# A change to a kernel

A Trainium2 kernel in raw Bass. Each change is traced through the code before it is run; then its result is given, and at the end why.

## The inputs

From the reference program:

~~~python
D_MODEL = 1024
BATCH = 1
SEQ = 512
DEPTH = 2
HEAD_DIM = 64
MLA_HEADS = 8
MLA_NOPE = 64
MLA_ROPE = 32
MLA_V = 64
MLA_Q_LORA = 384
MLA_KV_LORA = 256
ROPE_THETA = 10000.0
MOBA_HEADS = 8
MOBA_BLOCK = 256
MOBA_TOPK = 3
MOBA_QCHUNK = 32
SB_HEADS = 16
Q_BLOCK = 128
NUM_BUCKETS = 32
MAX_DISTANCE = 128
RMS_EPS = 1e-6
D_FF = -(-8 * D_MODEL // (3 * 256)) * 256
N_EVEN = (DEPTH + 1) // 2
N_ODD = DEPTH // 2
AB_IN = MLA_Q_LORA + MLA_KV_LORA + MLA_ROPE + 3 * MOBA_HEADS * HEAD_DIM
AB_OUT = MLA_HEADS * MLA_V + MOBA_HEADS * HEAD_DIM
SB_WIDTH = SB_HEADS * HEAD_DIM
kernel_name = 'hybrid_mla_moba_stickbreaking'
_drawn_inputs = setup_inputs
def setup_inputs(seed: int = 0) -> dict:
    key = jax.random.key(seed)
    ks = jax.random.split(key, 17)
    def nrm(k, shape, fan_in):
        return jax.random.normal(k, shape, jnp.float32) * (fan_in ** -0.5)
    def gain(k, shape):
        return 1.0 + 0.05 * jax.random.normal(k, shape, jnp.float32)
    return {
        'x': jax.random.normal(ks[0], (BATCH, SEQ, D_MODEL), jnp.float32),
        'mix_pre_g': gain(ks[1], (DEPTH, D_MODEL)),
        'mix_post_g': gain(ks[2], (DEPTH, D_MODEL)),
        'ffn_pre_g': gain(ks[3], (DEPTH, D_MODEL)),
        'ffn_post_g': gain(ks[4], (DEPTH, D_MODEL)),
        'ab_w_in': nrm(ks[5], (N_EVEN, D_MODEL, AB_IN), D_MODEL),
        'mla_q_norm_g': gain(ks[6], (N_EVEN, MLA_Q_LORA)),
        'mla_w_uq': nrm(ks[7], (N_EVEN, MLA_Q_LORA, MLA_HEADS * (MLA_NOPE + MLA_ROPE)), MLA_Q_LORA),
        'mla_kv_norm_g': gain(ks[8], (N_EVEN, MLA_KV_LORA)),
        'mla_w_ukv': nrm(ks[9], (N_EVEN, MLA_KV_LORA, MLA_HEADS * (MLA_NOPE + MLA_V)), MLA_KV_LORA),
        'ab_w_out': nrm(ks[10], (N_EVEN, AB_OUT, D_MODEL), AB_OUT),
        'rel_bias': 0.5 * jax.random.normal(ks[11], (NUM_BUCKETS, MOBA_HEADS), jnp.float32),
        'sb_w_qkv': nrm(ks[12], (N_ODD, D_MODEL, 3 * SB_WIDTH), D_MODEL),
        'sb_w_out': nrm(ks[13], (N_ODD, SB_WIDTH, D_MODEL), SB_WIDTH),
        'ffn_w_gate_up': nrm(ks[14], (DEPTH, D_MODEL, 2 * D_FF), D_MODEL),
        'ffn_w_down': nrm(ks[15], (DEPTH, D_FF, D_MODEL), D_FF),
    }
def setup_inputs(seed=0):
    import zlib
    import numpy as np
    out = dict(_drawn_inputs(seed))
    spreads = {}
    factors = {}
    for name, (base, spread) in spreads.items():
        noise = np.random.default_rng([zlib.crc32(name.encode()), seed]).standard_normal(out[name].shape)
        drawn = base * np.exp(spread * noise) if base else spread * noise
        out[name] = jnp.asarray(drawn.astype(out[name].dtype))
    for name, factor in factors.items():
        out[name] = (out[name] * factor).astype(out[name].dtype)
    return out
~~~

## The kernel

This version passes the check below. Parts that the changes do not touch are left out, as marked.

~~~python
import math
from contextlib import ExitStack
import numpy as np
import concourse.bass as bass
from concourse import mybir
F32 = mybir.dt.float32
F32R = mybir.dt.float32r
BF16 = mybir.dt.bfloat16
ALU = mybir.AluOpType
ACT = mybir.ActivationFunctionType
P = 128
T = 512
TT = T // P
D = 1024
KD = D // P
FF = 2816
KF = FF // P
EPS = 1e-6
NEG = -1e30
HD = 64
ROPE = 32
QL, KVL = 384, 256
KQ, KKV = QL // P, KVL // P
MLA_QH = HD + ROPE
MLA_SCALE = float(MLA_QH) ** -0.5
SCALE = float(HD) ** -0.5
THETA = 10000.0
NBUCKET, MAXDIST = 32, 128
# ... lines 29 to 32 left out
ROW_AT = {3: 0, 2: 512, 0: 896, 1: 1024}
COL_AT = {0: 0, 1: 512, 3: 896, 2: 1024}
CW = 1280
NSLOT = 3
AHEAD = 2
CH_IN = 0
# ... lines 39 to 49 left out
G_MIX_PRE, G_MIX_POST, G_FFN_PRE, G_FFN_POST, G_Q, G_KV, G_ROWS = 0, 16, 32, 48, 64, 67, 69
def rope_tables():
    half = ROPE // 2
# ... lines 53 to 56 left out
def bucket_onehot():
# ... lines 58 to 62 left out
    hot = (bucket[None, :] == np.arange(NBUCKET + 1)[:, None]) & (rel >= 0)[None, :]
    hot[NBUCKET] = rel < 0
    return hot.astype(np.float32)
class Chunk:
    def __init__(self, c0, i=0, per=0):
        assert per % NSLOT == 0
        self.c0, self.i, self.per = c0, i, per
        self.slot = c0 % NSLOT
        self.turn = c0 // NSLOT + i * (per // NSLOT)
        self.n = c0 + i * per
    def later(self, k):
        return Chunk(self.c0 + k, self.i, self.per)
# ... lines 75 to 86 left out
def bass_hybrid_two_layers(nc, x, mix_pre_g, mix_post_g, ffn_pre_g, ffn_post_g, ab_w_in,
                           mla_q_norm_g, mla_w_uq, mla_kv_norm_g, mla_w_ukv, ab_w_out, rel_bias,
                           sb_w_qkv, sb_w_out, ffn_w_gate_up, ffn_w_down, out):
    onehot_d = nc.inline_tensor(bucket_onehot(), name="bucket_onehot").ap()
# ... lines 91 to 113 left out
    with ctx:
        def sem(name):
            return ctx.enter_context(nc.semaphore(name))
        def sb(stack, name, shape, dt=F32):
            return stack.enter_context(nc.sbuf_tensor(name, shape, dt))
        hT = sb(ctx, "residual", [P, KD, T])
        with ExitStack() as s:
            h_tok = sb(s, "h_tokens", [P, KD, T])
        uh = sb(ctx, "u_hi", [P, KD, T], F32R)
        with ExitStack() as s:
            F = sb(s, "block_out", [P, KD, T])
        ul = sb(ctx, "u_lo", [P, KD, T], F32R)
        raw = sb(ctx, "w_raw", [P, NSLOT, 1024])
        wh = sb(ctx, "w_hi", [P, NSLOT, 1024], F32R)
        wl = sb(ctx, "w_lo", [P, NSLOT, 1024], F32R)
# ... lines 129 to 135 left out
        gains = sb(ctx, "gains", [P, G_ROWS])
# ... lines 137 to 144 left out
        ssx = sb(ctx, "ssx", [P, TT])
        eps_t = sb(ctx, "eps", [P, 1])
        with ExitStack() as at0:
# ... lines 148 to 158 left out
            with ExitStack() as s:
                xt = sb(s, "x_tokens", [P, TT, D])
                junk = sb(s, "x_squares", [P, D])
                graw = sb(s, "gain_rows", [G_ROWS, P])
            with ExitStack() as s:
                sb(s, "below_x", [P, TT * D + D + P])
                hot = sb(s, "onehot", [NBUCKET + 1, 640])
                rb = sb(s, "rel_bias_rows", [NBUCKET + 1, 8])
# ... lines 167 to 184 left out
        with ExitStack() as s:
            hidh = sb(s, "hidden_hi", [P, KF, T], F32R)
            hidl = sb(s, "hidden_lo", [P, KF, T], F32R)
# ... lines 188 to 200 left out
        ps = ctx.enter_context(nc.psum_tensor("banks", [P, 8, T], F32))
        def bank(b):
            return ps[:, b, :]
        def banks(b):
            return ps[:, b:b + 3, :].rearrange("p b n -> p (b n)")
        SC, PT, O_BANK, P_BANK = banks(0), banks(3), 6, 7
# ... lines 207 to 209 left out
        raw_in = [sem(f"raw_in{n}") for n in range(NSLOT)]
        ukv_in = [sem(f"ukv_in{n}") for n in range(2)]
        w_hi, w_lo, w_used = sem("w_hi_done"), sem("w_lo_done"), sem("w_used")
# ... lines 213 to 215 left out
        x_in = [sem(f"x_in{n}") for n in range(TT)]
        gains_in, tables_in, bias_in_sbuf = sem("gains_in"), sem("tables_in"), sem("bias_tables_in")
        gains_tr, gains_ready = sem("gains_transposed"), sem("gains_ready")
        x_tr, h_ready = sem("x_transposed"), sem("h_copied")
        uh_ready, u_ready = sem("u_hi_ready"), sem("u_ready")
        ssx_ready = sem("x_square_sums")
        sq_last = sem("last_squares")
        st_sum, st_rms, st_rinv = sem("stat_sums"), sem("stat_rms"), sem("stat_rinv")
        st_diag, st_bc, st_r = sem("stat_diag"), sem("stat_spread"), sem("stat_r_ready")
# ... lines 225 to 227 left out
        brow_mm, brow_sb, brow_out = sem("bias_rows_mm"), sem("bias_rows_sbuf"), sem("bias_rows_dram")
# ... lines 229 to 240 left out
        hid_hi, hid_lo = sem("hidden_hi_done"), sem("hidden_lo_done")
# ... lines 242 to 247 left out
        ht_mm, ht_even, ht_odd = sem("h_transposed"), sem("h_even_banks"), sem("h_odd_banks")
        gain_in, y_mm, y_ss, y_rms = sem("gain_rows_in"), sem("y_product"), sem("y_square_sums"), sem("y_rms")
        y_rinv, y_scaled = sem("y_rms_inverted"), sem("y_scaled")
        y_even, y_odd, y_out = sem("y_even_half"), sem("y_odd_half"), sem("y_out")
        EXP_SET, SQRT_SET, EXP_LN_SET, SILU_SET = 0, 3, 6, 18
        def load_functions(act, n):
            act.add_instruction(mybir.InstLoadActFuncSet(name=nc.get_next_instruction_name(), act_func_set_id=n,
                                                         engine=mybir.EngineType.Activation))
        def load(sp, c, src, kt, cols, stride=None):
            if c.c0 >= NSLOT:
                sp.wait_ge(w_lo, c.n - NSLOT + 1)
            stride = stride or cols
            dst = raw[:, c.slot, 0:kt * stride].rearrange("p (k n) -> p k n", k=kt)[:, :, 0:cols]
            sp.dma_start(dst, src.rearrange("(k p) n -> p k n", p=P)).then_inc(raw_in[c.slot], 16)
        def ukv(c):
            p, j = (c - CH_MLA) // 2, (c - CH_MLA) % 2
            return (ukv_in[p % 2], 48 * (p // 2 + 1)) if 0 <= p < MLA_PAIRS and j == 1 else None
# ... lines 265 to 270 left out
        def split_hi(act, c, also=None):
            if c.c0 >= CH_END:
                return
            if also:
                act.wait_ge(*also)
            act.wait_ge(raw_in[c.slot], 16 * (c.turn + 1))
            if c.c0 >= NSLOT:
                act.wait_ge(w_used, c.n - NSLOT + 1)
            w = width(c.c0)
            act.activation(wh[:, c.slot, 0:w], raw[:, c.slot, 0:w], ACT.Copy).then_inc(w_hi, 1)
        def split_lo(dve, c):
            if c.c0 >= CH_END:
                return
            dve.wait_ge(w_hi, c.n + 1)
            w = width(c.c0)
            dve.tensor_tensor(wl[:, c.slot, 0:w], raw[:, c.slot, 0:w], wh[:, c.slot, 0:w].bitcast(F32),
                              ALU.subtract).then_inc(w_lo, 1)
        def mm3(o, lh, ll, rh, rl, start, stop):
            nc.tensor.matmul(o, lh, rh, start=start, stop=False, skip_group_check=True)
            nc.tensor.matmul(o, lh, rl, start=False, stop=False, skip_group_check=True)
            return nc.tensor.matmul(o, ll, rh, start=False, stop=stop, skip_group_check=True)
        def project(pe, o, c, kt, stride, at, m, xh, xl, first=0, total=None, x_ready=None):
            total = total or kt
            for k in range(kt):
                if x_ready:
                    pe.wait_ge(x_ready[0], x_ready[1] + k + 1)
                s = slice(k * stride + at, k * stride + at + m)
                last = mm3(o, wh[:, c.slot, s], wl[:, c.slot, s], xh[:, first + k, :], xl[:, first + k, :],
                           start=(first + k == 0), stop=(first + k == total - 1))
            return last
        def stat_pe(pe, k, b, adds, last=None):
            pe.wait_ge(sq_added, adds)
            for t in range(TT):
                mm = nc.tensor.matmul(bank(b)[:, t:t + 1], acc[:, t * P:(t + 1) * P], ones[:, 0:1],
                                      start=(t == 0), stop=last is None, skip_group_check=True)
            if last is not None:
                pe.wait_ge(sq_last, last)
                for t in range(TT):
                    mm = nc.tensor.matmul(bank(b)[:, t:t + 1], sqt[:, t * P:(t + 1) * P], ones[:, 0:1],
                                          start=False, stop=True, skip_group_check=True)
            mm.then_inc(st_sum, 1)
# ... lines 312 to 315 left out
        def stat_act(act, k, b, width):
            if k:
                act.wait_ge(st_sum, k)
            else:
                act.wait_ge(ssx_ready, TT)
            act.activation(rms[:, :], bank(b)[:, 0:TT] if k else ssx[:, :], ACT.Sqrt, bias=eps_t[:, 0:1],
                           scale=1.0 / width).then_inc(st_rms, 1)
# ... lines 323 to 333 left out
        def stat_copy_dve(dve, k, b, dst):
            dve.wait_ge(st_bc, k + 1)
            nc.vector.tensor_copy(dst[:, :], bank(b)).then_inc(st_r, 1)
        def square(act, src, n, k):
            if n == 0:
                if k > 1:
                    act.wait_ge(st_sum, k - 1)
                act.activation(acc[:, :], src, ACT.Square).then_inc(sq_ready, 1)
            else:
                if AD0[k] + n > 1:
                    act.wait_ge(sq_added, AD0[k] + n - 1)
                act.activation(sqt[:, :], src, ACT.Square).then_inc(sq_ready, 1)
# ... lines 346 to 350 left out
        def square_h(act, n, k):
# ... lines 352 to 358 left out
            act.activation(dst, hT[:, n, :], ACT.Square).then_inc(sq_ready, 1)
# ... lines 360 to 369 left out
        def f_pe(pe, chunks, fn, n, operands, f0, b):
            if not (f0 == 0 and n is not None and isinstance(n, int) and n < 2):
                pe.wait_ge(f_read, fn * KD + n - 1)
            at = 0
            total = sum(kt for _, kt in chunks)
            for c, kt in chunks:
                pe.wait_ge(w_lo, c.n + 1)
# ... lines 377 to 382 left out
                last.then_inc(w_used, 1)
        def f_act(act, last_chunk, b, n, first, k, final=False):
            act.wait_ge(w_used, last_chunk.n + 1)
# ... lines 386 to 406 left out
        def out_part(pe, ch, n, o_at, k0, k1):
            c = Chunk(ch + n)
            if k0 == 0:
                pe.wait_ge(w_lo, c.n + 1)
# ... lines 411 to 414 left out
            if k1 == KD:
                last.then_inc(w_used, 1)
# ... lines 417 to 435 left out
        def res_dve(dve, r, k, g_post, g_pre, c):
            stat_dve(dve, k, 0, None)
            for n in range(KD + 1):
                if n < KD:
# ... lines 440 to 443 left out
                    dve.wait_ge(*((st_r, k + 1) if n else (st_bc, k + 1)))
                    nc.vector.scalar_tensor_tensor(tf[:, n % 2, :], F[:, n, :], gains[:, g_post + n:g_post + n + 1],
                                                   r_post[:, :] if n else bank(0), ALU.mult, ALU.mult)\
                        .then_inc(res_t, 1)
                if n == 0:
                    dve.wait_ge(res_t, KD * r + 1)
                    nc.vector.tensor_tensor(hT[:, 0, :], hT[:, 0, :], tf[:, 0, :], ALU.add).then_inc(res_h, 1)
                    nc.vector.tensor_copy(r_post[:, :], bank(0)).then_inc(st_r, 1)
                elif g_pre is not None:
                    m = n - 1
                    dve.wait_ge(uh_ready, KD * (r + 1) + m + 1)
                    nc.vector.scalar_tensor_tensor(ul[:, m, :], hT[:, m, :], gains[:, g_pre + m:g_pre + m + 1],
                                                   uh[:, m, :].bitcast(F32), ALU.mult, ALU.subtract)\
                        .then_inc(u_ready, 1)
                    if m == KD - 2:
                        split_lo(dve, Chunk(c + 2))
            if g_pre is None:
                return
            for n in range(1, KD):
                add_h_squares(dve, n, k + 1)
                if n == 3:
                    split_lo(dve, Chunk(c + 3))
            split_lo(dve, Chunk(c + 4))
        def res_act(act, r, k, g_pre, c):
            split_hi(act, Chunk(c + 2))
            for n in range(KD):
                act.wait_ge(res_h, KD * r + n + 1)
                act.activation(uh[:, n, :], hT[:, n, :], ACT.Copy, scale=gains[:, g_pre + n:g_pre + n + 1])\
                    .then_inc(uh_ready, 1)
            for n in range(KD):
                square_h(act, n, k + 1)
                if n == 3:
                    split_hi(act, Chunk(c + 3))
            split_hi(act, Chunk(c + 4))
        def res_pool(pool, r):
            for n in range(1, KD):
                pool.wait_ge(res_t, KD * r + n + 1)
                nc.gpsimd.tensor_tensor(hT[:, n, :], hT[:, n, :], tf[:, n % 2, :], ALU.add).then_inc(res_h, 1)
# ... lines 482 to 488 stand in the diff
                for cc, b in ((c, b0), (c.later(1), b1)):
                    mm = mm3(bank(b), wh[:, cc.slot, s], wl[:, cc.slot, s], uh[:, k, :], ul[:, k, :],
                             start=(k == 0), stop=(k == KD - 1))
                    if k == KD - 1:
                        mm.then_inc(w_used, 1)
        def gu_chunk(ch, n0, i=0):
            return Chunk(ch + 2 * n0, i, 6)
        def gu_sp(sp, ch, w):
            def tile(n0, i):
                c = gu_chunk(ch, n0, i)
                for half in range(2):
                    at = half * FF + n0 * P
                    src = w[:, at:at + P] if isinstance(i, int) and i == 0 else w[:, bass.ds(i * (3 * P) + at, P)]
                    load(sp, c.later(half), src, KD, P)
            tile(0, 0)
            with sp.Fori(0, (KF - 1) // 3) as i:
                for b in range(1, 4):
                    tile(b, i)
        def gu_pe(pe, ch, l, k):
            def tile(n0, i, halves=(0, 1)):
                c, b = gu_chunk(ch, n0, i), 2 * (n0 % 3)
                for half in halves:
                    cc = c.later(half)
                    pe.wait_ge(w_lo, cc.n + 1)
                    if n0 == 3 or not isinstance(i, int):
                        pe.wait_ge(gu_read, base_wait(l, n0, i, half))
                    project(pe, bank(b + half), cc, KD, P, 0, P, uh, ul).then_inc(w_used, 1)
            def base_wait(l, n0, i, half):
                return 2 * KF * l + 2 * (n0 - 3) + half + 1 + i * 6
            two_products(pe, gu_chunk(ch, 0), 0, 1, KD * (2 * l + 1), k)
# ... lines 519 to 524 left out
            with pe.Fori(1, (KF - 1) // 3) as i:
                for b in range(1, 4):
                    tile(b, i)
        def gu_act(act, ch, l, k):
            def hi(n0, i):
                act.wait_ge(act_mul, KF * l + n0 + i * 3 + 1)
                o = hidh[:, n0, :] if isinstance(i, int) else hidh[:, bass.ds(i * 3 + n0, 1), :]
                act.activation(o, us[:, n0 % 3, :], ACT.Copy).then_inc(hid_hi, 1)
            def tile(n0, i, first=False):
# ... lines 534 to 537 left out
                act.wait_ge(gu_read, 2 * KF * l + 2 * n0 + i * 6 + 1)
# ... lines 539 to 548 left out
        def gu_pool(pool, l):
            def tile(n0, i):
                pool.wait_ge(silu_done, KF * l + n0 + i * 3 + 1)
                pool.wait_ge(gu_read, 2 * KF * l + 2 * n0 + i * 6 + 2)
# ... lines 553 to 558 left out
        def gu_dve(dve, ch, l, k):
            def lo(n0, i):
                dve.wait_ge(hid_hi, KF * l + n0 + i * 3 + 1)
                o = hidl[:, n0, :] if isinstance(i, int) else hidl[:, bass.ds(i * 3 + n0, 1), :]
                h = hidh[:, n0, :] if isinstance(i, int) else hidh[:, bass.ds(i * 3 + n0, 1), :]
                nc.vector.tensor_tensor(o, us[:, n0 % 3, :], h.bitcast(F32), ALU.subtract).then_inc(hid_lo, 1)
            def tile(n0, i, first=False):
                c, b = gu_chunk(ch, n0, i), n0 % 3
                if first:
                    stat_dve(dve, k, 6, r_pre)
                    dve.wait_ge(st_r, k + 1)
                dve.wait_ge(w_used, c.n + 1)
                nc.vector.tensor_tensor(gs[:, b, :], bank(2 * b), r_pre[:, :], ALU.mult).then_inc(gu_read, 1)
                if not first:
                    split_lo(dve, c.later(3))
                dve.wait_ge(w_used, c.n + 2)
                nc.vector.tensor_tensor(us[:, b, :], bank(2 * b + 1), r_pre[:, :], ALU.mult).then_inc(gu_read, 1)
# ... lines 576 to 597 left out
        def dn_pe(pe, ch, fn, l):
            def operands(ready):
                def at(pe, k):
                    if ready:
                        pe.wait_ge(hid_lo, KF * l + k + 1)
# ... lines 603 to 613 left out
        def dn_act(act, ch, k):
            def tile(n0, i, first=False):
                c = Chunk(ch + 3 * n0, i, 6)
                final = n0 == KD - 1
                split_hi(act, c.later(3))
                split_hi(act, c.later(4))
                if final:
                    load_functions(act, SQRT_SET)
                f_act(act, c.later(2), 6 + n0 % 2, n0 + i * 2, first, k, final)
                if not final:
                    split_hi(act, c.later(5))
# ... lines 625 to 631 left out
        def dn_dve(dve, ch):
            def tile(n0, i):
                c = Chunk(ch + 3 * n0, i, 6)
                for j in range(3 if n0 < KD - 1 else 2):
                    split_lo(dve, c.later(3 + j))
# ... lines 637 to 642 left out
        def last_chunk(n0, i=0):
            return Chunk(CH_DN1 + n0, i, 3)
        def last_sp(sp, w):
            sp.wait_ge(sq_added, AD0[N_FFN1 + 1])
            sp.dma_start(tf[:, :, :].rearrange("p a n -> p (a n)"), ffn_post_g[1:2, :].to_broadcast([P, D]))\
                .then_inc(gain_in, 16)
            load(sp, last_chunk(0), w[0:P, :], 1, D)
            with sp.Fori(0, (KF - 1) // 3) as i:
                for b in range(1, 4):
                    load(sp, last_chunk(b, i), w[bass.ds(i * (3 * P) + b * P, P), :], 1, D)
        def last_splits(eng, split):
            with eng.Fori(0, (KF - 4) // 3) as i:
                for b in range(3):
                    split(eng, last_chunk(b + 3, i))
            split(eng, last_chunk(KF - 1))
        def last_pe(pe):
            for n, b in enumerate(BANK_ORDER):
                t, half = b // 2, b % 2
                if b < 6:
                    pe.wait_ge(gu_read, 4 * KF - 2 * (0, 2, 1)[t] - 1 + half)
                for m in range(4):
# ... lines 664 to 684 stand in the diff
        def last_act(act):
            for n, b in enumerate(BANK_ORDER):
# ... lines 687 to 692 stand in the diff
                act.activation(two_banks(y_tok, t), two_banks(ps, t), ACT.Square, accum_out=ssx[:, t:t + 1])\
                    .then_inc(y_ss, 1)
                act.wait_ge(y_ss, t + 1)
                act.activation(rms[:, t:t + 1], ssx[:, t:t + 1], ACT.Sqrt, bias=eps_t[:, 0:1], scale=1.0 / D)\
                    .then_inc(y_rms, 1)
        def last_dve(dve):
            for n, b in enumerate(BANK_ORDER):
                if b % 2:
                    dve.wait_ge(ht_mm, n + 1)
                    nc.vector.tensor_copy(h_tok[:, b, :], bank(b)).then_inc(ht_odd, 1)
            last_splits(dve, split_lo)
            dve.wait_ge(gain_in, 16)
            for t in range(TT):
# ... lines 706 to 708 left out
                nc.vector.scalar_tensor_tensor(two_banks(y_tok, t), two_banks(ps, t), rinv[:, t:t + 1],
                                               tf[:, :, :].rearrange("p a n -> p (a n)"), ALU.mult, ALU.mult)\
                    .then_inc(y_scaled, 1)
                dve.wait_ge(y_scaled, t + 1)
                dve.wait_ge(ht_even, TT)
# ... lines 714 to 720 left out
        IN_TILES = [(0, P), (P, P), (2 * P, P), (O1, P), (O1 + P, P), (O2 - HD, MLA_QH)]
        lat_gain = [G_Q, G_Q + 1, G_Q + 2, G_KV, G_KV + 1]
# ... lines 723 to 726 left out
        ROPE_ROWS = slice(HD, HD + ROPE)
# ... lines 728 to 733 left out
        def rope_rows_pool(pool, x, number, scaled):
            pool.wait_ge(*scaled)
            nc.gpsimd.tensor_tensor(rt[ROPE_ROWS, 1, :], x[ROPE_ROWS, :], cs[ROPE_ROWS, 0, :], ALU.mult)\
                .then_inc(rp_cos, 1)
            pool.wait_ge(rp_sw, number + 1)
            nc.gpsimd.tensor_tensor(rt[ROPE_ROWS, 0, :], rt[ROPE_ROWS, 0, :], cs[ROPE_ROWS, 1, :], ALU.mult)\
# ... lines 740 to 747 left out
        def item_done(eng, it):
            if it[5]:
                eng.wait_ge(w_used, it[3] + 1)
# ... lines 751 to 757 left out
        def item_pe(pe, it):
# ... lines 759 to 769 left out
            if first:
                pe.wait_ge(w_lo, c.n + 1)
            b = bank(item_bank(it))
            if kind == "mq":
                mm = project(pe, b[0:MLA_QH, :], c, KQ, 2 * MLA_QH, e * MLA_QH, MLA_QH, cqh, cql)
            elif kind == "mk":
                mm = project(pe, b[0:HD, :], c, KKV, P, e * HD, HD, ckh, ckl)
            elif kind == "mv":
                mm = project(pe, b, c, KKV, P, KKV * P, P, ckh, ckl)
            elif kind == "vt":
                for t in range(TT):
                    mm = nc.tensor.transpose(b[:, t * P:(t + 1) * P], scaled_tile(it)[:, t * P:(t + 1) * P], ident[:, :])
            else:
                mm = project(pe, b, c, KD, P, 0, P, uh, ul)
            mm.then_inc(w_used if last else pj_mm, 1)
# ... lines 785 to 823 left out
        def item_act(act, it):
# ... lines 825 to 830 left out
            if kind == "vt":
# ... lines 832 to 837 left out
                act.activation(b, src[:, :, 1, :], ACT.Copy).then_inc(pj_hi, 1)
# ... lines 839 to 844 left out
            act.activation(hi, scaled_tile(it)[rows, :], ACT.Copy).then_inc(pj_hi, 1)
        def item_scale(dve, it):
# ... lines 847 to 851 left out
            if kind[0] == "m":
                rows = slice(0, {"mq": MLA_QH, "mk": HD, "mv": P}[kind])
                r = r_q if kind == "mq" else r_kv
                scale = MLA_SCALE if kind == "mq" else 1.0
            else:
                rows, r, scale = slice(0, P), r_pre, SCALE if kind == "bq" else 1.0
# ... lines 858 to 863 left out
            nc.vector.scalar_tensor_tensor(scaled_tile(it)[rows, :], bank(item_bank(it))[rows, :], scale, r[rows, :],
                                           ALU.mult, ALU.mult).then_inc(pj_read, 1)
            if kind == "mq":
                rope_rows_dve(dve, scaled_tile(it), head_of(it) + 1, (pj_read, n + 1))
        def item_lo(dve, it):
# ... lines 869 to 882 left out
            nc.vector.tensor_tensor(lo, scaled_tile(it)[rows, :], hi.bitcast(F32), ALU.subtract).then_inc(pj_lo, 1)
# ... lines 884 to 890 left out
        def scores_pe(pe, hh):
# ... lines 892 to 902 left out
            for i in (3, 1, 2, 0):
                w, at, q = P * (i + 1), ROW_AT[i], slice(i * P, (i + 1) * P)
                mm = mm3(SC[:, at:at + w], qh[rows, b, q], ql[rows, b, q], kh[rows, b, 0:w], kl[rows, b, 0:w],
                         start=(i != 0), stop=True)
                if i != 2:
                    mm.then_inc(sc_done, 1)
        def scores_dve(dve, hh):
# ... lines 910 to 920 left out
            for x, i in enumerate((3, 1, 2, 0)):
                w, at = P * (i + 1), ROW_AT[i]
# ... lines 923 to 928 left out
            nc.vector.tensor_scalar(nmx[:, b, :], mx[:, b, :], -1.0, None, ALU.mult).then_inc(mx_neg, 1)
        def exp_act(act, hh):
            b = hh % 2
            act.wait_ge(mx_neg, hh + 1)
            for i in (3, 1, 2, 0):
                w, at = P * (i + 1), ROW_AT[i]
# ... lines 935 to 940 left out
        def norm_act(act, hh):
            b = hh % 2
            act.wait_ge(den_inv, hh + 1)
            for i in (3, 1, 2, 0):
                w, at = P * (i + 1), ROW_AT[i]
                ins = act.activation(logits[:, b, at:at + w], logits[:, b, at:at + w], ACT.Copy,
                                     scale=rden[:, b, i:i + 1])
            ins.then_inc(p_done, 1)
        def probs_pe(pe, hh):
# ... lines 950 to 954 left out
            for j in range(TT):
                for i in range(j, TT):
                    mm = nc.tensor.transpose(PT[:, COL_AT[j] + (i - j) * P:COL_AT[j] + (i - j + 1) * P],
                                             logits[:, hh % 2, ROW_AT[i] + j * P:ROW_AT[i] + (j + 1) * P], ident[:, :])
            mm.then_inc(pt_done, 1)
        def probs_act(act, hh):
# ... lines 961 to 963 left out
            act.activation(pth[:, :], PT[:, 0:CW], ACT.Copy).then_inc(pt_hi, 1)
# ... lines 965 to 968 left out
        def values(out_bank, v, buf, e, xh, xl, at0):
            for j in range(TT):
                w, at, cols = T - P * j, COL_AT[j] + at0, slice(HD * e, HD * e + P)
                mm = mm3(out_bank[:, P * j:T], v[0][:, buf, j, cols], v[1][:, buf, j, cols],
# ... lines 973 to 984 left out
        def o_act(act, p):
            act.wait_ge(pv_done, 2 * p + 2)
            act.activation(oh[p], bank(O_BANK), ACT.Copy).then_inc(o_hi, 1)
        def o_dve(dve, p):
            dve.wait_ge(o_hi, p + 1)
            nc.vector.tensor_tensor(ol[p], bank(O_BANK), oh[p].bitcast(F32), ALU.subtract).then_inc(o_lo, 1)
# ... lines 991 to 993 left out
        def sb_item_pe(pe, p, par, j):
            if sb_bank(p, j) == P_BANK:
                pe.wait_ge(qj_read, p * 4 + j)
            if j < 3:
                c = sb_chunk(p, j)
                pe.wait_ge(w_lo, c.n + 1)
                project(pe, bank(sb_bank(p, j)), c, KD, P, 0, P, uh, ul).then_inc(w_used, 1)
            else:
                tb = tf_sb(par, 2)
                for t in range(TT):
                    mm = nc.tensor.transpose(bank(P_BANK)[:, t * P:(t + 1) * P], tf[:, tb, t * P:(t + 1) * P],
                                             ident[:, :])
                mm.then_inc(qj_mm, 1)
# ... lines 1007 to 1020 left out
        def sb_item_act(act, p, par, j):
            if j == 3:
# ... lines 1023 to 1030 left out
                act.activation(b, src[:, :, 1, :], ACT.Copy).then_inc(qj_hi, 1)
# ... lines 1032 to 1035 left out
            act.activation(sq[2 * j][:, par, :], tf[:, tf_sb(par, j), :], ACT.Copy).then_inc(qj_hi, 1)
        def sb_scale(dve, p, par, j):
            dve.wait_ge(w_used, sb_chunk(p, j).n + 1)
# ... lines 1039 to 1041 left out
            nc.vector.scalar_tensor_tensor(tf[:, tf_sb(par, j), :], bank(b), -SCALE if j == 0 else 1.0,
                                           r_pre[:, :], ALU.mult, ALU.mult).then_inc(qj_read, 1)
        def sb_item_dve(dve, p, par, j):
            if j < 2:
                dve.wait_ge(qj_hi, p * 3 + j + 1)
                nc.vector.tensor_tensor(sq[2 * j + 1][:, par, :], tf[:, tf_sb(par, j), :],
                                        sq[2 * j][:, par, :].bitcast(F32), ALU.subtract).then_inc(qj_lo, 1)
# ... lines 1049 to 1055 left out
        def z_pe(pe, p, par, e, first=False):
# ... lines 1057 to 1061 left out
            Z = ZB[e]
            for j in (0, 1, 3, 2):
                w, at = T - P * j, COL_AT[j]
# ... lines 1065 to 1067 left out
                mm = nc.tensor.matmul(Z[:, at:at + P], identb[:, :], big[:, :], start=False, stop=False,
                                      skip_group_check=True)
            mm.then_inc(z_done, 1)
        def z_act_exp(act, p, e):
# ... lines 1072 to 1075 left out
            act.activation(lsp[:, :], ZB[e][:, 0:CW], ACT.Exp, scale=-1.0).then_inc(z_exp, 1)
# ... lines 1077 to 1093 left out
        def ns_dve_lo(dve, p, e):
            dve.wait_ge(ns_hi, p * 2 + e + 1)
            nc.vector.tensor_tensor(nsl[:, :], lsp[:, :], nsh[:, :].bitcast(F32), ALU.subtract).then_inc(ns_lo, 1)
        def c_pe(pe, p, e):
            hh = p * 2 + e
            pe.wait_ge(ns_lo, hh + 1)
            Z = ZB[e]
            for j in range(TT):
                for jj in range(j, TT):
                    at, w = COL_AT[j] + (jj - j) * P, T - P * jj
                    lt = negtri if jj == j else negones
                    for n in (nsh, nsl):
                        mm = nc.tensor.matmul(Z[:, at:at + w], lt[:, :], n[:, COL_AT[jj]:COL_AT[jj] + w],
                                              start=False, stop=False, skip_group_check=True)
            mm.then_inc(c_done, 1)
        def w_act(act, p, e, first=False):
# ... lines 1110 to 1113 left out
            act.activation(wf[:, :], ZB[e][:, 0:CW], ACT.Exp, scale=-1.0).then_inc(w_exp, 1)
# ... lines 1115 to 1132 left out
        def sb_o_act(act, p):
            act.wait_ge(sv_done, p * 2 + 2)
            o = soh[:, p, :] if isinstance(p, int) else soh[:, bass.ds(p, 1), :]
            act.activation(o, bank(O_BANK), ACT.Copy).then_inc(so_hi_s, 1)
        def sb_o_dve(dve, p):
# ... lines 1138 to 1140 left out
            nc.vector.tensor_tensor(o, bank(O_BANK), h.bitcast(F32), ALU.subtract).then_inc(so_lo_s, 1)
# ... lines 1142 to 1173 left out
        def sb_pair_act(act, p, par, first=False, last=False):
# ... lines 1175 to 1187 left out
            if last:
                split_hi(act, Chunk(CH_OUT1 + AHEAD))
# ... lines 1190 to 1195 left out
        def sb_pair_dve(dve, p, par, first=False, last=False):
# ... lines 1197 to 1211 left out
            if last:
                split_lo(dve, Chunk(CH_OUT1 + AHEAD))
# ... lines 1214 to 1218 left out
                sb_item_dve(dve, p + 1, q, 3)
                z_dve(dve, p + 1, 0)
                ns_dve_hi(dve, p + 1, 0)
                ns_dve_lo(dve, p + 1, 0)
            w_dve(dve, p, 1, first)
        def sb_turns(eng, pair):
            pair(eng, 0, 0, first=True)
            with eng.Fori(0, (SB_PAIRS - 2) // 2) as i:
                pair(eng, i * 2 + 1, 1)
                pair(eng, i * 2 + 2, 0)
            pair(eng, SB_PAIRS - 1, 1, last=True)
# ... lines 1230 to 1246 stand in the diff
            sp.wait_ge(h_ready, KD)
            sp.wait_ge(ssx_ready, TT)
            sp.dma_start(cs[ROPE_ROWS, :, :], rope_d.rearrange("a r t -> r a t")).then_inc(tables_in, 16)
            for p in range(MLA_PAIRS):
                load(sp, Chunk(CH_MLA + 2 * p), mla_w_uq[0][:, 2 * p * MLA_QH:2 * (p + 1) * MLA_QH], KQ, 2 * MLA_QH)
                c = Chunk(CH_MLA + 2 * p + 1)
                sp.wait_ge(w_lo, c.n - NSLOT + 1)
                for kv in range(2):
                    for h in range(2):
                        at = (2 * p + h) * 2 * HD + kv * HD
                        dst = raw[:, c.slot, kv * KKV * P:(kv + 1) * KKV * P].rearrange("p (k h n) -> p k h n", k=KKV, h=2)
                        sp.dma_start(dst[:, :, h, :], mla_w_ukv[0][:, at:at + HD].rearrange("(k p) n -> p k n", p=P))\
                            .then_inc(ukv_in[p % 2] if 2 * kv + h < 3 else raw_in[c.slot], 16)
            for m in range(MOBA_PAIRS):
                for j in range(3):
                    load(sp, Chunk(CH_MOBA + 3 * m + j),
                         ab_w_in[0][:, O3 + 512 * j + P * m:O3 + 512 * j + P * (m + 1)], KD, P)
# ... lines 1264 to 1266 left out
            with sp.Fori(0, SB_PAIRS) as p:
                for j in range(3):
                    load(sp, sb_chunk(p, j), sb_w_qkv[0][:, bass.ds(p * P + D * j, P)], KD, P)
# ... lines 1270 to 1279 left out
        def _(pool):
# ... lines 1281 to 1284 left out
            nc.gpsimd.memset(rb[NBUCKET:NBUCKET + 1, :], NEG).then_inc(tri_ready, 1)
# ... lines 1286 to 1293 left out
            pool.wait_ge(h_ready, KD)
            pool.wait_ge(ssx_ready, TT)
# ... lines 1296 to 1329 left out
            res_pool(pool, 1)
            for v in sv:
                ins = nc.gpsimd.memset(v[:, :, :, HD:2 * HD].bitcast(F32), 0.0)
            ins.then_inc(v1_ready, 1)
            def pair(pool, p, par, first=False, last=False):
                w_pool(pool, p, 0)
                w_pool(pool, p, 1)
            sb_turns(pool, pair)
            f_adds(pool, 2, N_POST_A1)
            res_pool(pool, 2)
            gu_pool(pool, 1)
# ... lines 1341 to 1358 stand in the diff
            act.activation(identb[:, :], ident[:, :], ACT.Copy)
# ... lines 1360 to 1366 stand in the diff
                k, first = lat_norm[n]
                if n == KQ + 1:
                    stat_act(act, N_CQ, 6, QL)
                act.wait_ge(in_scaled, n + 1)
                if n == 0:
                    act.wait_ge(brow_out, 16)
                act.activation(hi[:, m, :], tf[:, n % 2, :], ACT.Copy,
                               scale=gains[:, lat_gain[n]:lat_gain[n] + 1]).then_inc(lat_hi, 1)
                square(act, tf[:, n % 2, :], first, k)
            stat_act(act, N_CKV, 6, KVL)
            act.wait_ge(rp_done, 1)
            for b in range(3):
                ins = act.activation(mq[2][ROPE_ROWS, b, :], tf[ROPE_ROWS, 1, :], ACT.Copy)
            ins.then_inc(kr_hi, 1)
            load_functions(act, EXP_SET)
            for n, it in enumerate(items[0:6]):
# ... lines 1383 to 1390 left out
            for hh in range(NH0):
# ... lines 1392 to 1410 left out
                if hh == NH0 - 2:
                    split_hi(act, Chunk(CH_OUT0 + AHEAD))
# ... lines 1413 to 1416 left out
            res_act(act, 0, N_POST_A0, G_FFN_PRE, CH_GU0)
# ... lines 1418 to 1420 left out
            res_act(act, 1, N_POST_F0, G_MIX_PRE + KD, CH_SB)
            stat_act(act, N_SB, 0, D)
            load_functions(act, EXP_LN_SET)
            sb_split_act(act, 1, 0)
            sb_item_act(act, 0, 0, 0)
            sb_item_act(act, 0, 0, 1)
            z_act_exp(act, 0, 0)
            sb_item_act(act, 0, 0, 3)
            z_act_ln(act, 0, 0)
            sb_item_act(act, 1, 1, 0)
            sb_item_act(act, 1, 1, 1)
            sb_turns(act, sb_pair_act)
            sb_o_act(act, SB_PAIRS - 1)
            out_act(act, CH_OUT1, N_POST_A1)
# ... lines 1435 to 1468 stand in the diff
                if 2 <= n:
                    m = n - 2
                    k, j = lat_norm[m]
                    dve.wait_ge(sq_ready, SQ0[k] + j + 1)
                nc.vector.tensor_tensor(tf[rows, n % 2, :], bank(n)[rows, :], r_pre[rows, :], ALU.mult)\
                    .then_inc(in_scaled, 1)
                if n < 5:
                    hi, lo, m = lat_dst[n]
                    if n == KQ + 1:
                        stat_dve(dve, N_CQ, 6, None)
                    dve.wait_ge(lat_hi, n + 1)
                    nc.vector.scalar_tensor_tensor(lo[:, m, :], tf[:, n % 2, :],
                                                   gains[:, lat_gain[n]:lat_gain[n] + 1],
                                                   hi[:, m, :].bitcast(F32), ALU.mult, ALU.subtract)\
# ... lines 1483 to 1488 left out
            for b in range(3):
                ins = nc.vector.tensor_tensor(mq[3][ROPE_ROWS, b, :], tf[ROPE_ROWS, 1, :],
                                              mq[2][ROPE_ROWS, b, :].bitcast(F32), ALU.subtract)
            ins.then_inc(kr_lo, 1)
            dve.wait_ge(st_r, 3)
# ... lines 1494 to 1508 left out
            for hh in range(NH0):
# ... lines 1510 to 1534 left out
                if hh == NH0 - 2:
                    split_lo(dve, Chunk(CH_OUT0 + AHEAD))
            o_dve(dve, NH0 // 2 - 1)
            out_dve(dve, CH_OUT0)
            res_dve(dve, 0, N_POST_A0, G_MIX_POST, G_FFN_PRE, CH_GU0)
            gu_dve(dve, CH_GU0, 0, N_FFN0)
            dn_dve(dve, CH_DN0)
            res_dve(dve, 1, N_POST_F0, G_FFN_POST, G_MIX_PRE + KD, CH_SB)
# ... lines 1543 to 1545 left out
            dve.wait_ge(st_r, N_SB + 1)
# ... lines 1547 to 1558 left out
            ns_dve_lo(dve, 0, 0)
            sb_item_dve(dve, 1, 1, 0)
            sb_item_dve(dve, 1, 1, 1)
            sb_turns(dve, sb_pair_dve)
            sb_o_dve(dve, SB_PAIRS - 1)
            out_dve(dve, CH_OUT1)
            res_dve(dve, 2, N_POST_A1, G_MIX_POST + KD, G_FFN_PRE + KD, CH_GU1)
            gu_dve(dve, CH_GU1, 1, N_FFN1)
            last_dve(dve)
        @block.tensor
        def _(pe):
# ... lines 1570 to 1593 stand in the diff
                    pe.wait_ge(st_r, 1)
                    stat_pe(pe, N_CQ, 6, AD0[N_CKV])
            spread_pe(pe, N_CQ, 6)
            pe.wait_ge(lat_ready, 3)
            item_pe(pe, items[0])
            pe.wait_ge(st_r, N_CQ + 1)
            stat_pe(pe, N_CKV, 6, AD0[N_CKV + 1])
            pe.wait_ge(lat_ready, 5)
            item_pe(pe, items[1])
            spread_pe(pe, N_CKV, 6)
            for n in range(2, 8):
# ... lines 1605 to 1637 left out
            two_products(pe, Chunk(CH_SB), 6, 7, 2 * KD, N_SB)
# ... lines 1639 to 1643 left out
            pe.wait_ge(st_r, N_SB + 1)
# ... lines 1645 to 1677 left out
~~~

## The check

Each version is built for the chip and then run in the instruction-level simulator with its race detector on. The run must end, and the outputs must be finite and agree with the reference within bounds. A version can fail by a data race, a semaphore race, a deadlock, NaN or inf, wrong values, a read of memory that it has not written, or a refusal by the build. The simulator fills memory that was never written with NaN and refuses most reads of bytes that still belong to an earlier tile.

## Change 1, to the kernel above

~~~diff
--- before.py
+++ after.py
@@ -482,7 +482,8 @@
         def two_products(pe, c, b0, b1, x_ready, r_copied):
             for n in range(2):
                 pe.wait_ge(w_lo, c.n + n + 1)
-            pe.wait_ge(st_r, r_copied)
+            if r_copied:
+                pe.wait_ge(st_r, r_copied)
             for k in range(KD):
                 pe.wait_ge(u_ready, x_ready + k + 1)
                 s = slice(k * P, (k + 1) * P)
@@ -664,21 +665,27 @@
                     mm = nc.tensor.transpose(bank(b)[:, m * P:(m + 1) * P], hT[:, 4 * half + m, t * P:(t + 1) * P],
                                              ident[:, :])
                 mm.then_inc(ht_mm, 1)
-            for k in range(KF):
-                c = last_chunk(k)
-                pe.wait_ge(w_lo, c.n + 1)
+            def products(k, b):
+                c, t, half = last_chunk(k), b // 2, b % 2
+                tok, cols = slice(t * P, (t + 1) * P), slice(half * T, (half + 1) * T)
+                return mm3(bank(b), hidh[:, k, tok], hidl[:, k, tok], wh[:, c.slot, cols], wl[:, c.slot, cols],
+                           start=(k == 0), stop=(k == KF - 1))
+            for k in range(KF - NSLOT):
+                pe.wait_ge(w_lo, last_chunk(k).n + 1)
                 pe.wait_ge(hid_lo, KF + k + 1)
                 for n, b in enumerate(BANK_ORDER if k == 0 else range(8)):
-                    t, half = b // 2, b % 2
                     if k == 0:
-                        pe.wait_ge(ht_odd if half else ht_even, n // 2 + 1)
-                    tok, cols = slice(t * P, (t + 1) * P), slice(half * T, (half + 1) * T)
-                    mm = mm3(bank(b), hidh[:, k, tok], hidl[:, k, tok], wh[:, c.slot, cols], wl[:, c.slot, cols],
-                             start=(k == 0), stop=(k == KF - 1))
-                    if k == KF - 1 and half:
-                        mm.then_inc(y_mm, 1)
-                if k < KF - 1:
-                    mm.then_inc(w_used, 1)
+                        pe.wait_ge(ht_odd if b % 2 else ht_even, n // 2 + 1)
+                    mm = products(k, b)
+                mm.then_inc(w_used, 1)
+            for t in range(TT):
+                for k in range(KF - NSLOT, KF):
+                    if t == 0:
+                        pe.wait_ge(w_lo, last_chunk(k).n + 1)
+                        pe.wait_ge(hid_lo, KF + k + 1)
+                    products(k, 2 * t)
+                    mm = products(k, 2 * t + 1)
+                mm.then_inc(y_mm, 1)
         y_tok = F
         def two_banks(x, t):
             return x[:, 2 * t:2 * t + 2, :].rearrange("p a n -> p (a n)")
@@ -687,6 +694,7 @@
                 if b % 2 == 0:
                     act.wait_ge(ht_mm, n + 1)
                     act.activation(h_tok[:, b, :], bank(b), ACT.Copy).then_inc(ht_even, 1)
+            load_functions(act, SQRT_SET)
             last_splits(act, split_hi)
             for t in range(TT):
                 act.wait_ge(y_mm, t + 1)
@@ -1230,17 +1238,17 @@
         block = ctx.enter_context(nc.Block())
         @block.sync
         def _(sp):
-            for v, (g, r0, n) in enumerate(((mix_pre_g, G_MIX_PRE, 16), (mix_post_g, G_MIX_POST, 16),
-                                            (ffn_pre_g, G_FFN_PRE, 16), (ffn_post_g, G_FFN_POST, 16),
-                                            (mla_q_norm_g, G_Q, KQ), (mla_kv_norm_g, G_KV, KKV))):
-                sp.dma_start(graw[r0:r0 + n, :], g.rearrange("l (k p) -> (l k) p", p=P)).then_inc(gains_in, 16)
+            def load_in(n):
+                at, cols = IN_TILES[n]
+                load(sp, Chunk(CH_IN + n), ab_w_in[0][:, at:at + cols], KD, cols, P)
+            load_in(0)
             for t in range(TT):
                 sp.dma_start(xt[:, t, :], x[0, t * P:(t + 1) * P, :]).then_inc(x_in[t], 16)
-            for n, (at, cols) in enumerate(IN_TILES):
-                load(sp, Chunk(CH_IN + n), ab_w_in[0][:, at:at + cols], KD, cols, P)
-                if n == 2:
-                    sp.dma_start(hot[:, :], onehot_d).then_inc(bias_in_sbuf, 16)
-                    sp.dma_start(rb[0:NBUCKET, :], rel_bias).then_inc(bias_in_sbuf, 16)
+            load_in(1)
+            sp.dma_start(hot[:, :], onehot_d).then_inc(bias_in_sbuf, 16)
+            sp.dma_start(rb[0:NBUCKET, :], rel_bias).then_inc(bias_in_sbuf, 16)
+            for n in range(2, len(IN_TILES)):
+                load_in(n)
             sp.wait_ge(brow_sb, 1)
             sp.dma_start(bias_t.ap(), brow[:, :].unsqueeze(1).to_broadcast([8, P, 640])).then_inc(brow_out, 16)
             sp.wait_ge(brow_out, 16)
@@ -1341,18 +1349,23 @@
             last_pool(pool)
         @block.scalar
         def _(act):
+            for g, r0, n in ((mix_pre_g, G_MIX_PRE, 16), (mix_post_g, G_MIX_POST, 16), (ffn_pre_g, G_FFN_PRE, 16),
+                             (ffn_post_g, G_FFN_POST, 16), (mla_q_norm_g, G_Q, KQ), (mla_kv_norm_g, G_KV, KKV)):
+                act.dma_start(graw[r0:r0 + n, :], g.rearrange("l (k p) -> (l k) p", p=P)).then_inc(gains_in, 16)
+            split_hi(act, Chunk(0))
             act.wait_ge(gains_ready, 1)
-            for n in range(AHEAD):
-                split_hi(act, Chunk(n))
             for k in range(KD):
-                act.wait_ge(h_ready, k + 1)
-                act.activation(uh[:, k, :], hT[:, k, :], ACT.Copy, scale=gains[:, k:k + 1]).then_inc(uh_ready, 1)
-                if k % 2:
-                    t = k // 2
-                    act.wait_ge(x_in[t], 16)
-                    if t:
-                        act.wait_ge(ssx_ready, t)
-                    act.activation(junk[:, :], xt[:, t, :], ACT.Square, accum_out=ssx[:, t:t + 1]).then_inc(ssx_ready, 1)
+                act.wait_ge(x_tr, k + 1)
+                act.activation(uh[:, k, :], bank(k), ACT.Copy, scale=gains[:, k:k + 1]).then_inc(uh_ready, 1)
+                if k in (1, KD - 1):
+                    split_hi(act, Chunk(1 if k == 1 else 2))
+            for t in range(TT):
+                act.wait_ge(x_in[t], 16)
+                if t:
+                    act.wait_ge(ssx_ready, t)
+                act.activation(junk[:, :], xt[:, t, :], ACT.Square, accum_out=ssx[:, t:t + 1]).then_inc(ssx_ready, 1)
+                if t == 1:
+                    split_hi(act, Chunk(3))
             act.wait_ge(consts_ready, 2)
             act.activation(negtri[:, :], tri_f[:, :], ACT.Copy, scale=-1.0)
             act.activation(negones[:, :], ones[:, :], ACT.Copy, scale=-1.0)
@@ -1360,7 +1373,8 @@
             act.activation(big[:, :], tri_f[:, :], ACT.Copy, scale=-NEG).then_inc(tri_r_ready, 1)
             stat_act(act, N_X, None, D)
             for n in range(len(IN_TILES)):
-                split_hi(act, Chunk(CH_IN + n + AHEAD), ukv(CH_IN + n + AHEAD))
+                if n > 1:
+                    split_hi(act, Chunk(CH_IN + n + AHEAD), ukv(CH_IN + n + AHEAD))
                 if n == len(IN_TILES) - 1:
                     break
                 hi, _, m = lat_dst[n]
@@ -1435,34 +1449,32 @@
             stat_act(act, N_POST_A1, 0, D)
             res_act(act, 2, N_POST_A1, G_FFN_PRE + KD, CH_GU1)
             gu_act(act, CH_GU1, 1, N_FFN1)
-            load_functions(act, SQRT_SET)
             last_act(act)
         @block.vector
         def _(dve):
             dve.wait_ge(gains_tr, 1)
             nc.vector.tensor_copy(gains[:, :], bank(7)[:, 0:G_ROWS]).then_inc(gains_ready, 1)
             dve.wait_ge(gains_ready, 1)
-            for k in range(KD + 1):
-                if k < KD:
-                    dve.wait_ge(x_tr, k + 1)
-                    nc.vector.tensor_copy(hT[:, k, :], bank(k)).then_inc(h_ready, 1)
-                if k:
-                    m = k - 1
-                    dve.wait_ge(uh_ready, m + 1)
-                    nc.vector.scalar_tensor_tensor(ul[:, m, :], hT[:, m, :], gains[:, m:m + 1],
-                                                   uh[:, m, :].bitcast(F32), ALU.mult, ALU.subtract)\
-                        .then_inc(u_ready, 1)
-                if k == 2:
-                    for n in range(AHEAD):
-                        split_lo(dve, Chunk(n))
-            split_lo(dve, Chunk(AHEAD))
+            split_lo(dve, Chunk(0))
+            for k in range(KD):
+                dve.wait_ge(x_tr, k + 1)
+                nc.vector.tensor_copy(hT[:, k, :], bank(k)).then_inc(h_ready, 1)
+                dve.wait_ge(uh_ready, k + 1)
+                dve.wait_ge(h_ready, k + 1)
+                nc.vector.scalar_tensor_tensor(ul[:, k, :], hT[:, k, :], gains[:, k:k + 1],
+                                               uh[:, k, :].bitcast(F32), ALU.mult, ALU.subtract)\
+                    .then_inc(u_ready, 1)
+                if k == 1:
+                    split_lo(dve, Chunk(1))
+            split_lo(dve, Chunk(2))
             dve.wait_ge(brow_mm, 1)
             nc.vector.tensor_copy(brow[:, 0:T], bank(6)[0:8, :])
             nc.vector.tensor_copy(brow[:, T:640], bank(7)[0:8, 0:640 - T]).then_inc(brow_sb, 1)
+            split_lo(dve, Chunk(3))
             stat_dve(dve, N_X, 5, r_pre)
             dve.wait_ge(st_r, 1)
             for n in range(len(IN_TILES)):
-                if n:
+                if n > 1:
                     split_lo(dve, Chunk(CH_IN + n + AHEAD))
                 dve.wait_ge(w_used, CH_IN + n + 1)
                 rows = slice(0, P) if n < 5 else ROPE_ROWS
@@ -1570,24 +1582,26 @@
             pe.wait_ge(consts_ready, 1)
             pe.wait_ge(gains_in, 16 * 6)
             nc.tensor.transpose(bank(7)[:, 0:G_ROWS], graw[:, :], ident[0:G_ROWS, 0:G_ROWS]).then_inc(gains_tr, 1)
-            for k in range(KD):
-                if k == KD - 1:
-                    pe.wait_ge(gains_ready, 1)
-                for t in range(TT):
-                    if k == 0:
-                        pe.wait_ge(x_in[t], 16)
+            for t in range(TT):
+                pe.wait_ge(x_in[t], 16)
+                for k in range(KD):
+                    if t == 0 and k == KD - 1:
+                        pe.wait_ge(gains_ready, 1)
                     mm = nc.tensor.transpose(bank(k)[:, t * P:(t + 1) * P], xt[:, t, k * P:(k + 1) * P], ident[:, :])
-                mm.then_inc(x_tr, 1)
-            for n, (_, cols) in enumerate(IN_TILES):
+                    if t == TT - 1:
+                        mm.then_inc(x_tr, 1)
+            pe.wait_ge(u_ready, 2)
+            two_products(pe, Chunk(CH_IN), 0, 1, 0, 0)
+            pe.wait_ge(bias_in_sbuf, 32)
+            nc.tensor.matmul(bank(6)[0:8, :], rb[:, :], hot[:, 0:T], start=True, stop=True)
+            nc.tensor.matmul(bank(7)[0:8, 0:640 - T], rb[:, :], hot[:, T:640], start=True, stop=True)\
+                .then_inc(brow_mm, 1)
+            for n in range(2, len(IN_TILES)):
+                cols = IN_TILES[n][1]
                 c = Chunk(CH_IN + n)
                 pe.wait_ge(w_lo, c.n + 1)
-                project(pe, bank(n)[0:cols, :], c, KD, P, 0, cols, uh, ul,
-                        x_ready=(u_ready, 0) if n == 0 else None).then_inc(w_used, 1)
-                if n == 0:
-                    pe.wait_ge(bias_in_sbuf, 32)
-                    nc.tensor.matmul(bank(6)[0:8, :], rb[:, :], hot[:, 0:T], start=True, stop=True)
-                    nc.tensor.matmul(bank(7)[0:8, 0:640 - T], rb[:, :], hot[:, T:640], start=True, stop=True)\
-                        .then_inc(brow_mm, 1)
+                project(pe, bank(n)[0:cols, :], c, KD, P, 0, cols, uh, ul).then_inc(w_used, 1)
+                if n == 3:
                     spread_pe(pe, N_X, 5)
                 if n == 4:
                     pe.wait_ge(brow_sb, 1)
~~~

### Trace

1. Hunks in order.
 - `two_products`: the `st_r` wait becomes conditional.
 - `last_pe`: k-outer for 19 chunks, then t-outer for the last three; `w_used`, `y_mm`, eight banks.
 - `last_act` and the scalar body: `load_functions(act, SQRT_SET)` moves behind the `h_tok` copies.
 - SP: gain DMAs leave; chunk 0 loads before x, chunk 1 after.
 - ACT: issues the gain DMAs, splits chunks 0 to 3 early, builds `uh` from `bank(k)` after `x_tr`, and does the x squares afterwards.
 - ACT and DVE input loops: splits start at n = 2.
 - DVE: new order of `hT`, `ul`, `split_lo`.
 - PE: t-outer transposes, `two_products` for tiles 0 and 1, bias rows next, spread at n == 3.

2. `if r_copied`: the input call passes 0. The printed layer-2 call passes `N_SB`, and `gu_pe` passes its k. `stat_act` treats only index 0 as the x statistic, so those later indices are nonzero and keep their wait.

3. Start-up. ACT issues six DMAs into `gains_in`; PE waits for `16 * 6`, the full sum, so partial completion cannot satisfy it. An ACT-issued plain DMA is legal hardware DGE. `split_hi(Chunk(0))` waits for `raw_in[0]` at 16, from SP's first load, which has no wait. ACT then waits for `gains_ready`, from DVE after PE's `gains_tr`, and PE needs only the constants and the already issued DMAs. No cycle.

4. Transposes. At t = 0, k = 7, PE waits for `gains_ready`, so the gains copy has left bank 7. For t = 0..2 nothing is signalled; at t = 3 each k increments `x_tr`. Count k+1 means that bank k holds all four column blocks, since PE matmuls complete in order. While bank k is read, PE writes bank k+1 or later. All four `x_in` waits remain.

5. `uh` from PSUM. ACT reads `bank(k)` fp32 after `x_tr` k+1, legal for ScalarE. DVE copies the same bank after the same `x_tr`. Both only read, so no bytes are contested and the values match the old `hT` source. The Trainium skill's PSUM page, however, says that two engines reading one bank and quadrant at once collide on the chip, reads against reads included. Nothing orders ACT's `bank(k)` read against DVE's. Whether the check counts two reads as a conflict is not printed; this stays the main risk.

6. `ul`. DVE waits for `uh_ready` k+1 and `h_ready` k+1 before reading `hT[:, k, :]`; the second closes the same-engine read after write. `gains` was waited for. Thus `u_ready` m proves that both readers of banks 0..m-1 are done.

7. `two_products(pe, Chunk(CH_IN), 0, 1, 0, 0)`. PE has `u_ready` at 2, so banks 0 and 1 are free. It needs `w_lo` 2: DVE gives 1 before its loop and 2 after k = 1, fed by ACT's `split_hi(Chunk(1))` after its own k = 1. ACT needs `raw_in[1]`, issued after x without a wait. Inside, k = 0 passes at once, k = 4 waits for `u_ready` 5, k = 7 for 8. Could `w_used` be out of order? The chunk 0 increment is on its last matmul, then chunk 1's, giving 1 and 2. Both tiles are 128 columns at stride 128, so `s` fits.

8. Bias rows in banks 6 and 7 follow `u_ready` 8, so their reads are over. The memset of row 32 of `rb` by Pool can reach PE only through `consts_ready`; its increments are in left-out lines, while that wait still stands. `hot` and `rb` start behind `below_x`, the size of x, junk and a row, so the early DMA does not touch `xt` or `graw`.

9. Splits. `split_hi(Chunk(2))` after k = 7 has no `w_used` wait. `split_hi(Chunk(3))` at t = 1 waits for `w_used` 1, which needs `uh_ready` 8 (given earlier by ACT) and `w_lo` 2. SP loads chunk 3 after `w_lo` 1, chunk 4 after 2, chunk 5 after 3. DVE's `split_lo(Chunk(3))` follows `w_hi` 4, which carries the release of slot 0, so `wl` slot 0 is free. Loop values: n = 2 splits 4, n = 5 splits 7 with its `ukv` wait; no chunk is skipped or split twice.

10. Cycle search. PE projects n = 2 on `w_lo` 3 and n = 3 on `w_lo` 4, both issued by DVE before `stat_dve`. The first needs nothing but `w_hi` 3; the second follows `brow_mm`, which PE sent earlier. PE then spreads into bank 5, and DVE copies `r_pre`. DVE n = 0 and 1 use `w_used` 1 and 2. ACT n = 0 waits for `brow_out`, issued by SP after load 5 and `brow_sb`, both reachable. DVE n = 2 needs `w_hi` 5; ACT n = 2 gives it on `w_used` 2. PE n = 4 then gets `w_lo` 5. At n = 3 chunk 5 needs `w_used` 3, already there. PE n = 5 writes bank 5 after the `st_r` 1 wait at n == 4. Bank 6 is reused after `brow_sb`.

11. Squares. ACT reads `xt[:, t, :]` and chains `junk` by `ssx_ready` t. Users of that space on SP and Pool still wait for `h_ready` KD and `ssx_ready` TT. `brow`'s allocation is in left-out lines; its copy was not ordered behind the t = 3 square before either, but the earlier squares were ordered behind `uh_ready` waits. The t = 0..2 squares have lost that order. The rows it is computed from sit beyond `below_x`, and nothing printed puts `brow` over x. No fault can be rested on it.

12. `last_pe`. Main loop k = 0..18 gives 19 `w_used` increments. Chunk 21, the last split, waits for chunk 18's use, exactly the last one. Chunks 19, 20, 21 fill three distinct slots and are never reloaded. For t = 0 the waits on `w_lo` and `hid_lo` are made for 19, 20, 21; t = 1..3 inherit them. Each bank gets k = 0..21 once, start at 0, stop at 21. `y_mm` t+1 is on bank 2t+1's last product, after bank 2t's. While ACT squares banks 0 and 1, PE writes 2 to 7. `y_tok` is `F`, over `ul`, whereas PE reads `hidh`, `hidl`, `wh`, `wl`: no overlap.

13. Table load. The `h_tok` copies now run with the earlier set; copy is in every set. The load precedes the first Sqrt.

14. Weighing. Counts, slots and banks agree, and no wait cycle exists. The riskiest new access is ACT's read of `bank(k)` beside DVE's; both sit behind `x_tr`, and the next writer is held by `pe.wait_ge(u_ready, 2)` and the per-k waits inside `two_products`. Only a checker that treats two reads as a bank conflict would fail it, under B. The forecast is a pass.

Verdict before the run: it passes the check (chance of passing: 80 in 100).

### Result

The version failed with a data race.

~~~text
PsumBankConflict: PSUM bank conflict (core 0): Activation READ(banks) and the earlier DVE READ(banks) both use PSUM bank 0, partitions 0-31, and nothing orders them: the earlier instruction is DVE instruction #3 and engine Activation is only synchronized with DVE instructions through #1.
Prior Instruction I-2116 : DVE TensorCopy wait:S[x_transposed]>=1 out=[dt.float32@residual_set:[[4096, 128], [1, 512]]] in=[dt.float32@banks_set:[[4096, 128], [1, 512]]]  update:S[h_copied]++1
Current Instruction I-786 : ACT Activation wait:S[x_transposed]>=1 out=[dt.float32r@u_hi_set:[[4096, 128], [1, 512]]] in=[dt.float32@banks_set:[[4096, 128], [1, 512]], 0, dt.float32@gains_set:[[69, 128], [1, 1]], 0] func=ActivationFunctionType.Copy  update:S[u_hi_ready]++1
~~~

## Trying a fix

Step 5 named this hazard: ACT's `uh` read and DVE instruction #3, the `hT` copy, share bank 0, both released by `x_transposed` at 1. The bank reads need an order; waiting on `uh_ready` before DVE's copy supplies it for all eight banks and keeps `uh` from PSUM.

~~~diff
--- before.py
+++ after.py
@@ -1459,6 +1459,6 @@
             for k in range(KD):
                 dve.wait_ge(x_tr, k + 1)
+                dve.wait_ge(uh_ready, k + 1)
                 nc.vector.tensor_copy(hT[:, k, :], bank(k)).then_inc(h_ready, 1)
-                dve.wait_ge(uh_ready, k + 1)
                 dve.wait_ge(h_ready, k + 1)
                 nc.vector.scalar_tensor_tensor(ul[:, k, :], hT[:, k, :], gains[:, k:k + 1],
~~~

`uh_ready` k+1 comes only after ACT has read `bank(k)`, so DVE's copy of that bank is ordered behind it, and `u_ready` still follows both reads. ACT's loop waits for `x_tr` and for loads of chunks 1 and 2, never for this copy, so no cycle arises. No count changes. A fault hidden behind this first stop, in the early squares or the tail of `last_pe`, is the remaining risk; a pass is more likely. Chance of passing: 86 in 100.

The patched version passed the check.

The run confirms that ordering the two reads of each bank is enough for the check; it was not run on a chip. The patch cures the fault and keeps `uh` built from PSUM. It gives up only DVE's freedom to copy bank k beside or before ACT's read. Making ACT wait for `h_ready` k+1 before that read would order the pair too.

## Why change 1 failed

The deciding rule is stated on the Trainium skill's PSUM page: two engines need an order between their accesses to one bank in the same 32 partitions, even if both only read. In the original kernel the `uh` copy read `hT[:, k, :]` behind `act.wait_ge(h_ready, k + 1)`, so it did not touch these banks. On a chip such a collision raises an error and mostly returns wrong data to the readers.

The trace in hindsight. Step 5 found the exact pair, quoted the chip rule and kept it as the main risk, but discounted it with "Both only read, so no bytes are contested" and "Whether the check counts two reads as a conflict is not printed". The check section does not name bank conflicts, but it has a race detector on. The unordered pair broke a stated rule of the chip, which should have weighed against a pass.

Step 14 then offered "both sit behind `x_tr`" as protection. A shared predecessor releases both reads and does not order them against each other. The waits it named, `pe.wait_ge(u_ready, 2)` and those inside `two_products`, hold back PE as the next writer and say nothing about ACT against DVE. ACT's only wait on DVE before its read of bank 0 is `act.wait_ge(gains_ready, 1)`, which DVE answers before it copies that bank.

Step 6 is true for PE but does not help the pair; in the patched version the same `uh_ready` wait stands before the copy instead of after it. The counts in steps 7, 9 and 12 hold when redone: `w_used` reaches 1 and 2, `last_pe` has 19 outer trips, and chunk 21 waits on chunk 18's use.

Step 11 has a false sentence that did not decide the run: before the change, `brow`'s copy was ordered behind the t = 3 square. DVE reached that copy after `split_lo(dve, Chunk(AHEAD))`, which waits for `w_hi` 3, and ACT gave that count only after all four squares. The change drops this order for all four, not just t = 0..2, because ACT now splits chunk 2 before the squares.

To carry over. When a change lets a second engine read a PSUM bank directly instead of an SBUF copy, look for an order between the two readers themselves, by a wait of one on the other, direct or through a third engine. A common wait on the producer does not order them, and two engines' unordered reads in one bank and quadrant count as a conflict.
